# A change to a kernel

A Trainium2 kernel in Tile. Each change is traced through the code before it is run; then its result is given, and at the end why.

## The inputs

From the reference program:

~~~python
D_MODEL = 1024
BATCH = 1
SEQ = 1024
DEPTH = 1
ATT_HEADS = 8
ATT_KV_HEADS = 2
ATT_HEAD_DIM = 64
ATT_GROUP = ATT_HEADS // ATT_KV_HEADS
WINDOW = 128
ATT_BLOCK = 128
RET_HEADS = 4
RET_KEY_DIM = 128
RET_VAL_DIM = 256
RET_CHUNK = 128
D_FF = -(-8 * D_MODEL // (3 * 256)) * 256
EPS = 1e-6
ATT_Q_W = ATT_HEADS * ATT_HEAD_DIM
ATT_KV_W = ATT_KV_HEADS * ATT_HEAD_DIM
RET_QK_W = RET_HEADS * RET_KEY_DIM
RET_V_W = RET_HEADS * RET_VAL_DIM
IN_WIDTHS = (ATT_Q_W, ATT_KV_W, ATT_KV_W, RET_QK_W, RET_QK_W, RET_V_W, RET_V_W, D_MODEL, D_MODEL)
D_IN = sum(IN_WIDTHS)
kernel_name = "hybrid_swa_sink_alibi_retention_gated_swiglu"
_drawn_inputs = setup_inputs
def setup_inputs(seed: int = 0) -> dict:
    key = jax.random.key(seed)
    ks = jax.random.split(key, 16)
    f32 = jnp.float32
    def w(k, shape, fan_in):
        return jax.random.normal(k, shape, f32) * (fan_in ** -0.5)
    return {
        "x": jax.random.normal(ks[0], (BATCH, SEQ, D_MODEL), f32),
        "norm_mix": 1.0 + 0.02 * jax.random.normal(ks[1], (DEPTH, D_MODEL), f32),
        "w_in": w(ks[2], (DEPTH, D_MODEL, D_IN), D_MODEL),
        "att_sinks": 0.5 * jax.random.normal(ks[3], (DEPTH, ATT_HEADS), f32),
        "ret_gn_gain": 1.0 + 0.02 * jax.random.normal(ks[4], (DEPTH, RET_V_W), f32),
        "w_att_o": w(ks[5], (DEPTH, ATT_Q_W, D_MODEL), ATT_Q_W),
        "w_ret_o": w(ks[6], (DEPTH, RET_V_W, D_MODEL), RET_V_W),
        "w_out": w(ks[7], (DEPTH, D_MODEL, D_MODEL), D_MODEL),
        "norm_ffn": 1.0 + 0.02 * jax.random.normal(ks[8], (DEPTH, D_MODEL), f32),
        "w_gate": w(ks[9], (DEPTH, D_MODEL, D_FF), D_MODEL),
        "w_up": w(ks[10], (DEPTH, D_MODEL, D_FF), D_MODEL),
        "w_down": w(ks[11], (DEPTH, D_FF, D_MODEL), D_FF),
        "final_norm": 1.0 + 0.02 * jax.random.normal(ks[12], (D_MODEL,), f32),
    }
def setup_inputs(seed=0):
    import zlib
    import numpy as np
    out = dict(_drawn_inputs(seed))
    spreads = {}
    factors = {'norm_mix': 3.416,
     'att_sinks': 35.392,
     'ret_gn_gain': 8.0,
     'norm_ffn': 12.333,
     'final_norm': 8.352}
    for name, (base, spread) in spreads.items():
        noise = np.random.default_rng([zlib.crc32(name.encode()), seed]).standard_normal(out[name].shape)
        drawn = base * np.exp(spread * noise) if base else spread * noise
        out[name] = __import__('jax').numpy.asarray(drawn.astype(out[name].dtype))
    for name, factor in factors.items():
        out[name] = (out[name] * factor).astype(out[name].dtype)
    return out
~~~

## The kernel

This version passes the check below. Parts that the changes do not touch are left out, as marked.

~~~python
from contextlib import ExitStack
import numpy as np
import concourse.bass as bass
import concourse.tile as tile
from concourse import mybir
from concourse.masks import make_identity
from concourse._compat import with_exitstack
F32 = mybir.dt.float32
F32R = mybir.dt.float32r
AF = mybir.ActivationFunctionType
ALU = mybir.AluOpType
P = 128
S = 1024
D = 1024
FF = 2816
KD = D // P
NH = 2
HT = S // NH
NB = S // P
NF = FF // P
EPS = 1e-6
@with_exitstack
def trunk(ctx, tc, xT, gmix, gffn, ggn, gfin, sinks, w_in, w_rv, w_att_o, w_ret_o, w_out,
          w_gate, w_up, w_down, c_bias, c_bias0, c_mask, c_mT, c_dt, c_dq, c_dk, outT):
# ... lines 25 to 27 left out
    const = ctx.enter_context(tc.tile_pool(name="const", bufs=1))
    sm = ctx.enter_context(tc.tile_pool(name="sm", bufs=3))
    up = ctx.enter_context(tc.tile_pool(name="up", bufs=NSLOT))
    wst = ExitStack()
    wp = wst.enter_context(tc.tile_pool(name="wp", bufs=4))
    dr = ctx.enter_context(tc.tile_pool(name="dr", bufs=1, space=bass.MemoryType.DRAM))
    pj = ctx.enter_context(tc.tile_pool(name="pj", bufs=4, space=bass.MemoryType.PSUM))
    pa = ctx.enter_context(tc.tile_pool(name="pa", bufs=4, space=bass.MemoryType.PSUM))
    def ut(name, dt=F32):
        return up.tile([P, HT], dt, tag="u", name=name)
    def bank(name):
        return pj.tile([P, 512], F32, tag="pj", name=name)
    def abank(name):
        return pa.tile([P, 512], F32, tag="pa", name=name)
    def cload(src, name, pool=None, dt=F32):
        t = (pool or const).tile(list(src.shape), dt, name=name)
        nc.gpsimd.dma_start(t, src)
        return t
    gmix_s = const.tile([P, KD], F32, name="gmix_s")
    nc.scalar.dma_start(gmix_s, gmix)
    ident = const.tile([P, P], F32, name="ident")
    make_identity(nc, ident)
    ones = const.tile([P, 1], F32, name="ones")
    nc.gpsimd.memset(ones, 1.0)
    mhalf = const.tile([P, 4], F32, name="mhalf")
    nc.gpsimd.memset(mhalf, -0.5)
    d_m1 = dr.tile([KD, NH, P, HT], F32, name="d_m1")
# ... lines 55 to 61 stand in the diff
        nc.scalar.copy(out=hi, in_=raw)
        low(lo, raw, hi, eng)
    def wpart(w, a, b=1024, eng=None):
        hi, lo, raw, src = w
        c = slice(a, min(b, src.shape[1]))
        nc.sync.dma_start(raw[:, c], src[:, c])
        split(raw[:, c], hi[:, c], lo[:, c], eng)
    def wload(src, name, defer=False):
        if len(src.shape) == 3:
            src = src.rearrange("p k c -> p (k c)")
        n = src.shape[1]
        raw = wp.tile([P, 1024], F32, tag="raw", name=name + "_r", bufs=2)
        hi = wp.tile([P, 1024], F32R, tag="whi", name=name + "_h")
        lo = wp.tile([P, 1024], F32R, tag="wlo", name=name + "_l")
        w = hi, lo, raw, src
        if not defer:
            wpart(w, 0)
        return w
    def mm3(ps, wh, wl, xh, xl, start, stop):
        nc.tensor.matmul(ps, lhsT=wh, rhs=xh, start=start, stop=False)
        nc.tensor.matmul(ps, lhsT=wh, rhs=xl, start=False, stop=False)
        nc.tensor.matmul(ps, lhsT=wl, rhs=xh, start=False, stop=stop)
    def proj_half(w, X, half, nk, name):
        wh, wl = w[:2]
        ps = bank(name)
        for k in range(nk):
            c = slice(k * P, (k + 1) * P)
            xh, xl = X[k][half]
            mm3(ps, wh[:, c], wl[:, c], xh, xl, k == 0, k == nk - 1)
        return ps
    def gained(src, g, name):
        hi = ut(name + "_h", F32R)
        lo = ut(name + "_l", F32R)
        nc.scalar.activation(hi, src, AF.Copy, scale=g)
        nc.vector.scalar_tensor_tensor(out=lo, in0=src, scalar=g, in1=hi.bitcast(F32), op0=ALU.mult, op1=ALU.subtract)
        return hi, lo
    def square_acc(acc, src, first, name):
        if first:
            nc.scalar.activation(acc, src, AF.Square)
        else:
# ... lines 102 to 114 stand in the diff
        nc.gpsimd.tensor_tensor(out=r, in0=r, in1=mhalf[:, :nb], op=ALU.pow)
        return r
    def rstd_bcast(r, n, name, bank=bank):
        nb = n // P
        psb = bank(name + "_b")
        for t in range(nb):
            nc.tensor.matmul(psb[:, t * P:(t + 1) * P], lhsT=r[:, t:t + 1].broadcast_to([P, P]), rhs=ident,
                             start=True, stop=True)
        return psb[:, :n]
    xv = xT.rearrange("(k p) (h c) -> k h p c", p=P, h=NH)
    ov = outT.rearrange("(k p) c -> k p c", p=P)
    wz = const.tile([P, 256], mybir.dt.bfloat16, name="wz")
    nc.vector.memset(wz, 0.0)
    pw = abank("warm")
    for a in range(18):
        nc.tensor.matmul(pw[:, :256], lhsT=wz[:, :P], rhs=wz, start=True, stop=True)
    hT = [[None, None] for _ in range(KD)]
    bc1 = [wp.tile([P, HT], F32, name=f"bc1{a}", bufs=1) for a in range(NH)]
    rn = const.tile([P, NB], F32, name="rn")
    wk = wload(w_in[U_AK], "wak", defer=True)
    wv = wload(w_in[U_AV], "wav", defer=True)
    wpart(wk, 0, 256)
    xs = [[None, None] for _ in range(KD)]
    lastx = [None]
    def xload(k, half):
        t = ut(f"x{k}{half}")
        lastx[0] = nc.sync.dma_start(t, xv[k, half])
        xs[k][half] = t
        hT[k][half] = gained(t, gmix_s[:, k:k + 1], f"z{k}{half}")
    def kv_step(ps, w, k, half):
        c = slice(k * P, (k + 1) * P)
        xh, xl = hT[k][half]
        mm3(ps, w[0][:, c], w[1][:, c], xh, xl, k == 0, k == KD - 1)
    W = {}
    pk_, pv_, accs = [], [], []
    region = ExitStack()
    region.enter_context(tc.manual_schedule(engines={mybir.EngineType.SP}))
    for half in range(NH):
        pk_.append(bank(f"ak_p{half}"))
        pv_.append(abank(f"av_p{half}"))
        for k in range(KD):
# ... lines 156 to 166 left out
            else:
                kv_step(pv_[half], wv, k, half)
                if k == 5:
                    rr = [rstd_sum([accs[0]], HT, "rs10", rn[:, 0:4], abank)]
# ... lines 171 to 173 left out
        if half == 1:
            after = ExitStack()
            after.enter_context(tc.issue_after(getattr(lastx[0], "ins", lastx[0])))
            W["q", 0] = wload(w_in[U_AQ], "waq0")
            region.close()
        acc = ut(f"ssq{half}")
        for k in range(KD):
            square_acc(acc, xs[k][half], k == 0, f"sq{k}{half}")
        accs.append(acc)
    gffn_s = cload(gffn, "gffn_s")
    ggn_s = cload(ggn, "ggn_s")
    gfin_s = cload(gfin, "gfin_s")
    sink_s = cload(sinks, "sink_s")
    dk_s = cload(c_dk, "dk_s")
    def times_rstd(out, ps, half, scale=None):
        if scale is None:
# ... lines 190 to 193 left out
    def store(dst, t):
        nc.scalar.dma_start(dst, t)
# ... lines 196 to 203 left out
    with tc.tile_pool(name="kp", bufs=1) as kp:
# ... lines 205 to 262 left out
        def s1(i, half, n2):
# ... lines 264 to 268 left out
            for m in range(2):
# ... lines 270 to 272 left out
                lo = P if n == 0 else 0
# ... lines 274 to 293 left out
            js = slice(4 * n2, 4 * n2 + 4)
# ... lines 295 to 313 left out
        def s2(i, half, n2):
            pt = abank(f"pt{i}{half}{n2}")
            for c in range(4):
                cs = slice(c * P, (c + 1) * P)
                nc.tensor.transpose(pt[:, cs], U[i, half][2][n2][:, cs], ident)
            pair = []
            for d in range(2):
# ... lines 321 to 324 left out
                hi = ut(f"pmh{i}{half}{n2}{d}", F32R)
                lo = ut(f"pml{i}{half}{n2}{d}", F32R)
# ... lines 327 to 329 left out
        def s3(i, half, n2):
            if n2 == 0:
                att[i][half] = ut(f"ath{i}{half}", F32R), ut(f"atl{i}{half}", F32R)
            ah, al = att[i][half]
            po = abank(f"po{i}{half}{n2}")
            for m in range(2):
# ... lines 336 to 338 left out
                for d in ds_:
                    b = n - d
                    bs = slice((b % 4) * P, (b % 4 + 1) * P)
# ... lines 342 to 345 left out
            cs = slice(n2 * 256, (n2 + 1) * 256)
# ... lines 347 to 396 left out
        for half in range(NH):
# ... lines 398 to 405 left out
    RT = {}
# ... lines 407 to 411 left out
        ps = proj_half(W["r" + which, h], hT, half, KD, f"r{which}_p{h}{half}")
# ... lines 413 to 415 left out
    def rv_chunk(h, c2):
        if c2 == 0:
            W["rv", h] = [wload(w_rv[h, s], f"wrv{h}{s}") for s in range(2)]
        ps = bank(f"rv_p{h}{c2}")
        vh = ut(f"rvh{h}{c2}", F32R)
        vl = ut(f"rvl{h}{c2}", F32R)
        for cc in range(2):
            t = 2 * c2 + cc
            oc = slice(cc * 256, (cc + 1) * 256)
            tt = slice((t % 4) * P, (t % 4 + 1) * P)
            for kk in range(KD):
                wh, wl = W["rv", h][kk // 4][:2]
                c = slice((kk % 4) * 256, (kk % 4 + 1) * 256)
                xh, xl = hT[kk][t // 4]
# ... lines 430 to 439 left out
    def r1(h, half):
        qT, kT = RT["q", h, half], RT["k", h, half]
        pk = abank(f"pk{h}{half}")
        ps = abank(f"rs{h}{half}")
        for c in range(4):
            cs = slice(c * P, (c + 1) * P)
            nc.tensor.transpose(pk[:, cs], kT[:, cs], ident)
        for c in range(4):
            cs = slice(c * P, (c + 1) * P)
# ... lines 449 to 452 left out
        hl = ut(f"sTh{h}{half}", F32R), ut(f"sTl{h}{half}", F32R)
# ... lines 454 to 457 left out
        hl = ut(f"qdh{h}{half}", F32R), ut(f"qdl{h}{half}", F32R)
        split(qd, *hl)
        RT["qd", h, half] = hl
    def vch(h, c):
        vh, vl = RT["v", h, c // 2]
        cs = slice((c % 2) * 256, (c % 2 + 1) * 256)
        return vh[:, cs], vl[:, cs]
    def r2a(h, half):
        kh, kl = RT["kn", h, half]
        for c2 in range(2):
            pst = abank(f"rst{h}{half}{c2}")
            cs_ = [c for c in (4 * half + 2 * c2, 4 * half + 2 * c2 + 1) if c < NB - 1]
            for c in cs_:
                cs = slice((c % 4) * P, (c % 4 + 1) * P)
# ... lines 472 to 484 left out
    def r2b(h, half):
        sh, sl = RT["s", h, half]
        qh, ql = RT["qd", h, half]
        ys = []
        for c2 in range(2):
# ... lines 490 to 492 left out
            for cc in range(2):
                c = 4 * half + 2 * c2 + cc
                cs = slice((c % 4) * P, (c % 4 + 1) * P)
# ... lines 496 to 514 left out
    def r3(h, half):
        ys = RT["y", h, half]
        for f in range(2):
            pt = abank(f"yt{h}{half}{f}")
            for c in range(4):
                nc.tensor.transpose(pt[:, c * P:(c + 1) * P],
                                    ys[c // 2][:, (c % 2) * 256 + f * P:(c % 2) * 256 + (f + 1) * P], ident)
            t = ut(f"on{h}{f}{half}")
            nc.scalar.activation(t, pt, AF.Copy, scale=ggn_s[:, 2 * h + f:2 * h + f + 1])
            store(d_on[2 * h + f, half], t)
    ret = [[None, None] for _ in range(KD)]
    def rg_chunk(b, half):
        if half == 0:
            W["rg", b] = wload(w_in[U_RG + b], f"wrg{b}")
        ps = proj_half(W["rg", b], hT, half, KD, f"rg_p{b}{half}")
        on = ut(f"onr{b}{half}")
# ... lines 531 to 534 left out
        nc.vector.tensor_tensor(out=s, in0=s, in1=on, op=ALU.mult)
        hl = ut(f"reh{b}{half}", F32R), ut(f"rel{b}{half}", F32R)
        split(s, *hl)
        ret[b][half] = hl
    def proj_chunks(h):
        c = [lambda w=w, hf=hf: rqk_chunk(h, hf, w) for w in ("q", "k") for hf in range(NH)]
# ... lines 541 to 543 left out
    rest = [lambda b=b, hf=hf: rg_chunk(b, hf) for b in range(KD) for hf in range(NH)]
    for h in range(4):
# ... lines 546 to 549 left out
        for half in range(NH):
            r1(h, half)
            fl.pop(0)()
            r2a(h, half)
            fl.pop(0)()
            r2b(h, half)
            fl.pop(0)()
            if h == 3:
                fl.pop(0)()
            r3(h, half)
            if h < 3:
                fl.pop(0)()
    for f in rest[8:]:
        f()
    mT = [[None, None] for _ in range(KD)]
    for b in range(KD):
        w = wload(w_ret_o[b], f"wro{b}")
        for half in range(NH):
# ... lines 568 to 573 left out
            nc.vector.tensor_tensor(out=sg, in0=ps, in1=sg, op=ALU.mult)
            nc.vector.tensor_tensor(out=m1, in0=m1, in1=sg, op=ALU.add)
            hl = ut(f"mh{b}{half}", F32R), ut(f"ml{b}{half}", F32R)
            split(m1, *hl)
            mT[b][half] = hl
    gf_ = gffn_s
    hn = [[None, None] for _ in range(KD)]
    bc2 = [ut(f"bc2{half}") for half in range(NH)]
    accs2 = []
    x2t = [[None, None] for _ in range(KD)]
    WO = {}
    def wo_x(b, half):
        t = ut(f"x2{b}{half}")
        nc.sync.dma_start(t, xv[b, half])
        x2t[b][half] = t
    def wo_w(b, half):
        r = fraw(w_out[b].rearrange("p k c -> p (k c)"), f"wout{b}{half}_r")
        WO[b, half] = [fsplit(r[:, c:c + 512], f"wout{b}{half}{c}") for c in (0, 512)]
    def wo_mm(b, half):
        ps = bank(f"wo_p{b}{half}")
        for k in range(KD):
            wh, wl = WO[b, half][k // 4]
# ... lines 596 to 601 stand in the diff
        nc.vector.tensor_tensor(out=t, in0=WO.pop((b, half)), in1=t, op=ALU.add)
        store(d_x2[b, half], t)
        if b == 0:
            accs2.append([ut(f"ssq2{half}")])
        if b < KD - 2:
            square_acc(accs2[half][0], t, b == 0, f"sq2{b}{half}")
        else:
            accs2[half].append(ut(f"sq2{b}{half}"))
            nc.scalar.activation(accs2[half][-1], t, AF.Square)
    def normed(b, half):
        t = x2t[b][half]
        nc.vector.scalar_tensor_tensor(out=t, in0=t, scalar=gf_[:, b:b + 1], in1=bc2[half],
                                       op0=ALU.mult, op1=ALU.mult)
        hn[b][half] = t
    def bc2_store(half, r):
        nc.scalar.copy(out=bc2[half], in_=rstd_bcast(r, HT, f"rs2{half}"))
    NJ = KD // 2
    X7 = {q: [None] * NJ for q in ("b11", "b21", "b22", "t1", "t2", "t3", "t4")}
    def xhi(q, j, t):
        hl = ut(f"X{q}{j}h", F32R), ut(f"X{q}{j}l", F32R)
        nc.scalar.copy(out=hl[0], in_=t)
        X7[q][j] = hl
    def xlo(q, j, t):
        low(X7[q][j][1], t, X7[q][j][0])
    wst.close()
# ... lines 627 to 639 stand in the diff
        t = fr.tile([P, 512], F32, tag="fsum", name=name, bufs=4)
        nc.vector.tensor_tensor(out=t, in0=a, in1=b, op=ALU.add)
        return t
    E = mybir.EngineType
    manual = ExitStack()
    manual.enter_context(tc.manual_schedule(engines={E.DVE, E.Activation, E.Pool, E.SP}))
    steps, at = [], {}
    def ahead(k, f):
        at.setdefault(max(k, 0), []).append(f)
    for half in range(NH):
        for b in range(KD):
            k = len(steps)
            ahead(k - 3, lambda b=b, half=half: wo_x(b, half))
# ... lines 653 to 671 stand in the diff
        def raw(self, key):
            c = slice(0, 1024) if key[:2] == "ra" else slice(1024, 2048)
            self.s[key] = fraw(self.src[:, c], f"{self.name}_{key}")
        def cut(self, key, src):
            self.s[key] = fsplit(src, f"{self.name}_{key}")
        def add(self, key, a, b):
            self.s[key] = fsum(a, b, f"{self.name}_{key}")
        def done(self, r, c, t):
            if self.gate:
                s = ut(f"fs{self.p}{r}{c}") if (r, c) == (0, 0) else t
                nc.scalar.activation(s, t, AF.Silu)
                SIL[self.p, r, c] = s
# ... lines 684 to 690 stand in the diff
            b = {2: 1, 3: 5}.get(k, k)
            if get:
# ... lines 693 to 699 stand in the diff
            if k == 1:
                s["p1"] = ut(n + "_p1")
                nc.scalar.copy(out=s["p1"], in_=s["b", 1])
# ... lines 703 to 712 stand in the diff
                t = ut(f"{n}_c{k}")
                if k == 5:
                    tt(out=t, in0=s["m"], in1=s["b", 5], op=ALU.subtract)
                elif k == 4:
                    tt(out=t, in0=s["m"], in1=s["b", 4], op=ALU.add)
                else:
                    tt(out=t, in0=s["b", 5], in1=s["n"], op=ALU.subtract)
                self.done(r, c, t)
        def prep(self, k, rb):
            s = self.s
            if k == 1:
                self.cut("a11", s[rb][:, A11])
            elif k == 2:
                self.cut("a12", s[rb][:, A12])
            elif k == 6:
                self.cut("w2", s["s2"])
            elif k == 7:
                self.cut("w3", s["s3"])
            elif k == 5:
                self.cut("w1", s["s1"])
            elif k == 4:
# ... lines 734 to 736 left out
        def sums(self, k, rb):
            s = self.s
            if k == 1:
                self.add("s1", s["ra"][:, A21], s["ra"][:, A22])
            elif k == 2:
                self.add("s2", s["s1"], s[rb][:, A11])
            elif k == 3:
                self.add("s3", s["ra"][:, A21], s[rb][:, A11])
            else:
                self.add("s4", s["s2"], s[rb][:, A12])
    units = [Unit(w[p], f"f{k}{p}", p, k == "g") for p in range(NF // 2) for w, k in ((w_gate, "g"), (w_up, "u"))]
    NFILL, LEAD = 8, 6
    fsteps = []
    for i in range(NFILL):
        fsteps.append((units[i], 1))
        if i > 0:
            fsteps.append((units[i - 1], 2))
    fsteps.append((units[NFILL - 1], 2))
    for i, u in enumerate(units):
        fsteps += [(u, k) for k in ((6, 7, 5, 4, 3) if i < NFILL else (1, 6, 2, 7, 5, 4, 3))]
    for k, (u, q) in enumerate(fsteps, NWO):
        steps.append((lambda u=u, q=q: u.mm(q), lambda u=u, q=q: u.evac(q)))
        full = u not in units[:NFILL]
        rb = "rb" if full else "rc"
        if q == 1:
            ahead(k - LEAD - 3, lambda u=u: u.raw("rb"))
            if full:
                ahead(k - LEAD - 2, lambda u=u: u.raw("ra"))
                for d, i in ((1, 1), (0, 2), (-1, 3), (-3, 4)):
                    ahead(k - LEAD - d, lambda u=u, i=i: u.sums(i, "rb"))
        if q == 6 and not full:
            ahead(k - LEAD - 4, lambda u=u: u.raw("ra"))
            ahead(k - LEAD - 3, lambda u=u: u.raw("rc"))
            for d, i in ((2, 1), (1, 2), (0, 3), (-2, 4)):
                ahead(k - LEAD - d, lambda u=u, i=i: u.sums(i, "rc"))
        ahead(k - LEAD, lambda u=u, q=q, rb=rb: u.prep(q, "rb" if q in (1, 2) else rb))
    class Items:
        def __init__(self):
            self.l, self.due, self.i = [], [], 0
        def add(self, f):
            self.l.append(f)
        def split(self, q, j, t, d=2):
            n = len(self.l)
            self.due += [(n + d - 1, lambda: xhi(q, j, t())), (n + d + 1, lambda: xlo(q, j, t()))]
        def take(self, n):
            for _ in range(n):
                for f in [f for i, f in self.due if i <= self.i]:
                    f()
                self.due = [(i, f) for i, f in self.due if i > self.i]
                if self.l:
                    self.l.pop(0)()
# ... lines 788 to 792 left out
    for b in range(KD):
        late0.add(lambda b=b: normed(b, 0))
        late0.split("b21" if b % 2 else "b11", b // 2, lambda b=b: hn[b][0])
    T = [[[None] for _ in range(5)] for _ in range(NJ)]
    for j in range(NJ):
        e0, o0, e1, o1 = [lambda j=j, d=d, h=h: hn[2 * j + d][h] for h in range(NH) for d in range(2)]
        t1, t2, t3, t4 = [lambda j=j, i=i: T[j][i][0] for i in range(1, 5)]
        late1.add(lambda j=j: normed(2 * j, 1))
        late1.add(lambda j=j: normed(2 * j + 1, 1))
        late1.add(lambda j=j, a=e0, b=e1: tt2(T[j][1], None, a, b, ALU.subtract))
        late1.add(lambda j=j, a=o1, b=t1: tt2(T[j][2], f"t2_{j}", a, b, ALU.add))
        late1.split("t2", j, t2)
    for j in range(NJ):
        e0, o0, e1, o1 = [lambda j=j, d=d, h=h: hn[2 * j + d][h] for h in range(NH) for d in range(2)]
        t1, t2, t3, t4 = [lambda j=j, i=i: T[j][i][0] for i in range(1, 5)]
        late1.add(lambda j=j, a=e1, b=o1: tt2(T[j][3], None, a, b, ALU.subtract))
        late1.split("t3", j, t3)
        late1.split("t1", j, t1, 3)
    for j in range(NJ):
        e0, o0, e1, o1 = [lambda j=j, d=d, h=h: hn[2 * j + d][h] for h in range(NH) for d in range(2)]
        t1, t2, t3, t4 = [lambda j=j, i=i: T[j][i][0] for i in range(1, 5)]
# ... lines 814 to 960 stand in the diff
    dist = np.where(j <= i, i - j, i + P - j)
    bias = np.zeros((4, P, 2, P), np.float32)
    bias0 = np.zeros((4, P, 2, P), np.float32)
    for a in range(4):
        for g in range(2):
            slope = 2.0 ** -(4 * g + a + 1)
            bias[a, :, g] = -slope * dist
            bias0[a, :, g] = np.where(j <= i, -slope * dist, -1e30)
    mask = np.broadcast_to((j > i)[:, None, :], (P, 2, P)).astype(np.int32)
    mT = np.stack([(j >= i), (j < i)], 1).astype(np.float32)
    dt = np.zeros((P, 4, P), np.float32)
    dq = np.zeros((P, 4, P), np.float32)
# ... lines 973 to 981 left out
def _units(w, cols):
    k = w.shape[0] // P
    n = w.shape[1] // cols
    return w.reshape(k, P, n, cols).transpose(2, 1, 0, 3)
def _quads(w):
    k, n = w.shape[0] // (2 * P), w.shape[1] // (2 * P)
    q = w.reshape(k, 2, P, n, 2, P).transpose(3, 2, 4, 1, 0, 5)[:, :, ::-1]
    return q.reshape(n, P, 4 * k * P)
def _half_units(w, cols):
    u = _units(w, cols)
    n, _, k, _ = u.shape
    return u.reshape(n, P, 2, k // 2, cols).transpose(0, 2, 1, 3, 4)
def _layout(i):
    f = {k: np.asarray(v) for k, v in i.items()}
    W = f["w_in"][0]
# ... lines 997 to 999 left out
    win = np.concatenate([_units(m, P) for m in (ak, av, aq[:, perm], gr, ga, rq, rk, rg)])
    bias, bias0, mask, mT, dt, dq, dk = _consts()
    col = lambda v: v.reshape(-1, P).T
    return {
        "xT": f["x"].reshape(S, D).T,
        "gmix": col(f["norm_mix"][0]),
        "gffn": col(f["norm_ffn"][0]),
        "ggn": col(f["ret_gn_gain"][0]),
        "gfin": col(f["final_norm"]),
        "sinks": np.broadcast_to(f["att_sinks"], (P, 8)),
        "w_in": win,
        "w_rv": _half_units(rv, 256),
        "w_att_o": _units(f["w_att_o"][0][perm], P),
        "w_ret_o": _units(f["w_ret_o"][0], P),
# ... lines 1014 to 1020 stand in the diff
    import concourse.bacc as bacc
    from concourse.bass_utils import run_bass_kernel_spmd
    nc = bacc.Bacc("TRN2", target_bir_lowering=False, num_devices=1)
    arrays, args = {}, []
    for name, a in _layout(inputs).items():
        a = np.ascontiguousarray(a)
        arrays[f"in_{name}_dram"] = a
        args.append(nc.dram_tensor(f"in_{name}_dram", a.shape, mybir.dt.from_np(a.dtype), kind="ExternalInput").ap())
    out = nc.dram_tensor("out_0_dram", (D, S), F32, kind="ExternalOutput").ap()
    with tile.TileContext(nc) as tc:
        with tc.manual_schedule(engines={mybir.EngineType.PE}):
            trunk(tc, *args, out)
    r = run_bass_kernel_spmd(nc, [arrays], core_ids=[0])
    return np.ascontiguousarray(r.results[0]["out_0_dram"].T).reshape(1, S, D)
~~~

## The check

Each version is built for the chip and then run in the instruction-level simulator with its race detector on. The run must end, and the outputs must be finite and agree with the reference within bounds. A version can fail by a data race, a semaphore race, a deadlock, NaN or inf, wrong values, a read of memory that it has not written, or a refusal by the build. The simulator fills memory that was never written with NaN and refuses most reads of bytes that still belong to an earlier tile. Tile gives a tile its slot at its first write; tiles of one tag take their slots in the order in which the code first writes them, while other ready work may be reordered; a deadlock over slots is found when the kernel is built.

## Change 1, to the kernel above

~~~diff
--- before.py
+++ after.py
@@ -55,7 +55,8 @@
     d_gr = dr.tile([KD, NH, P, HT], F32, name="d_gr")
     d_on = dr.tile([KD, NH, P, HT], F32, name="d_on")
     d_x2 = dr.tile([KD, NH, P, HT], F32, name="d_x2")
-    d_a = dr.tile([NF, NH, P, HT], F32, name="d_a")
+    d_X = dr.tile([7, NF // 2, P, HT], F32, name="d_X")
+    d_S = dr.tile([2, KD // 2, P, NF // 2 * P], F32, name="d_S")
     def low(out, raw, hi, eng=None):
         (eng or nc.vector).tensor_tensor(out=out, in0=raw, in1=hi.bitcast(F32), op=ALU.subtract)
     def split(raw, hi, lo, eng=None):
@@ -102,13 +103,22 @@
             sq = ut(name)[:, :src.shape[1]]
             nc.scalar.activation(sq, src, AF.Square)
             nc.gpsimd.tensor_tensor(out=acc, in0=acc, in1=sq, op=ALU.add)
+    between = []
+    def tick():
+        if between:
+            between.pop(0)()
+    def rstd_mms(accs, n, name, bank=bank):
+        pss = bank(name + "_s")
+        return pss, [lambda t=t, a=a, acc=acc: nc.tensor.matmul(
+            pss[:, t:t + 1], lhsT=acc[:, t * P:(t + 1) * P], rhs=ones, start=a == 0, stop=a == len(accs) - 1,
+            skip_group_check=True) for t in range(n // P) for a, acc in enumerate(accs)]
     def rstd_sum(accs, n, name, r=None, bank=bank):
+        pss, mms = rstd_mms(accs, n, name, bank)
+        for f in mms:
+            f()
+        return rstd_end(pss, n, name, r)
+    def rstd_end(pss, n, name, r=None):
         nb = n // P
-        pss = bank(name + "_s")
-        for t in range(nb):
-            for a, acc in enumerate(accs):
-                nc.tensor.matmul(pss[:, t:t + 1], lhsT=acc[:, t * P:(t + 1) * P], rhs=ones,
-                                 start=a == 0, stop=a == len(accs) - 1)
         if r is None:
             r = sm.tile([P, 4], F32, tag="rstd", name=name + "_r")[:, :nb]
         nc.vector.tensor_scalar(out=r, in0=pss[:, :nb], scalar1=1.0 / D, scalar2=EPS, op0=ALU.mult, op1=ALU.add)
@@ -596,6 +606,8 @@
             c = slice(k % 4 * P, (k % 4 + 1) * P)
             xh, xl = mT[k][half]
             mm3(ps, wh[:, c], wl[:, c], xh, xl, k == 0, k == KD - 1)
+            tick()
+            tick()
         WO[b, half] = ps
     def wo_evac(b, half):
         t = x2t[b][half]
@@ -627,13 +639,16 @@
     fst = ExitStack()
     fr = fst.enter_context(tc.tile_pool(name="fr", bufs=1, reuse_waits="tile"))
     fw = fst.enter_context(tc.tile_pool(name="fw", bufs=1, reuse_waits="tile"))
+    fx = fst.enter_context(tc.tile_pool(name="fx", bufs=1, reuse_waits="tile"))
+    def wt(name):
+        return fx.tile([P, HT], F32, tag="wt", name=name, bufs=NWT)
     def fraw(src, name):
         t = fr.tile([P, 1024], F32, tag="fraw", name=name, bufs=4)
         nc.sync.dma_start(t, src)
         return t
     def fsplit(src, name):
-        hi = fw.tile([P, 512], F32R, tag="fwh", name=name + "_h", bufs=10)
-        lo = fw.tile([P, 512], F32R, tag="fwl", name=name + "_l", bufs=10)
+        hi = fw.tile([P, 512], F32R, tag="fwh", name=name + "_h", bufs=8)
+        lo = fw.tile([P, 512], F32R, tag="fwl", name=name + "_l", bufs=8)
         split(src, hi, lo)
         return hi, lo
     def fsum(a, b, name):
@@ -653,19 +668,38 @@
             ahead(k - 2, lambda b=b, half=half: wo_w(b, half))
             steps.append((lambda b=b, half=half: wo_mm(b, half), lambda b=b, half=half: wo_evac(b, half)))
     NWO = len(steps)
-    def product(ps, w, q, start, stop):
-        for j in range(NJ):
-            xh, xl = X7[q][j]
+    def product(ps, w, xs, start, stop):
+        for j, (xh, xl) in enumerate(xs):
             c = slice(j * P, (j + 1) * P)
-            nc.tensor.matmul(ps, lhsT=w[0][:, c], rhs=xh, start=start and j == 0, stop=False,
-                             skip_group_check=True)
-            nc.tensor.matmul(ps, lhsT=w[0][:, c], rhs=xl, start=False, stop=False, skip_group_check=True)
-            nc.tensor.matmul(ps, lhsT=w[1][:, c], rhs=xh, start=False, stop=stop and j == NJ - 1,
-                             skip_group_check=True)
+            for i, (a, x) in enumerate(((0, xh), (0, xl), (1, xh))):
+                nc.tensor.matmul(ps, lhsT=w[a][:, c], rhs=x, start=start and j == 0 and i == 0,
+                                 stop=stop and j == len(xs) - 1 and i == 2, skip_group_check=True)
+                tick()
     A21, A22 = slice(0, 512), slice(512, 1024)
     A11, A12 = A21, A22
-    SIL = {}
+    SIL, AT = {}, {}
     held, now = [], [0]
+    QN = ["b11", "b21", "t2", "t3", "t4", "t1", "b22"]
+    def keep(q, p, t, d):
+        held.append((now[0] + d, lambda: store(d_X[QN.index(q), p], t)))
+    def again(p):
+        t = ut(f"a0{p}")
+        nc.sync.dma_start(t, d_X[0, p])
+        AT[p, 0, 0] = t
+    def token_sums(p, i):
+        if i == 0:
+            t1, t3 = wt(f"a1{p}"), AT[p, 0, 1]
+            nc.vector.tensor_tensor(out=t1, in0=AT[p, 0, 0], in1=t3, op=ALU.subtract)
+            nc.vector.tensor_tensor(out=t3, in0=t3, in1=AT[p, 1, 1], op=ALU.subtract)
+            AT[p, "t1"] = t1
+            keep("t1", p, t1, 2)
+            keep("t3", p, t3, 2)
+        else:
+            t2, t4 = wt(f"a2{p}"), AT[p, 1, 0]
+            nc.vector.tensor_tensor(out=t2, in0=AT[p, 1, 1], in1=AT[p, "t1"], op=ALU.add)
+            nc.vector.tensor_tensor(out=t4, in0=t4, in1=t2, op=ALU.subtract)
+            keep("t2", p, t2, 2)
+            keep("t4", p, t4, 2)
     class Unit:
         def __init__(self, src, name, p, gate):
             self.src, self.name, self.p, self.gate, self.s = src, name, p, gate, {}
@@ -684,7 +718,14 @@
             else:
                 s = SIL.pop((self.p, r, c))
                 nc.vector.tensor_tensor(out=s, in0=t, in1=s, op=ALU.mult)
-                held.append((now[0] + 3, lambda: store(d_a[2 * self.p + r, c], s)))
+                AT[self.p, r, c] = s
+                if (r, c) == (1, 1) and 2 * self.p < NFILL:
+                    held.append((now[0], lambda: again(self.p)))
+                if (r, c) != (0, 1):
+                    keep({(0, 0): "b11", (1, 1): "b22", (1, 0): "b21"}[r, c], self.p, s, 3)
+                else:
+                    for i in range(2):
+                        held.append((now[0] + 1 + i, lambda i=i: token_sums(self.p, i)))
         def mm(self, k):
             s, n = self.s, self.name
             get = {1: bank, 6: abank, 7: abank, 5: bank, 4: abank}.get(k)
@@ -693,7 +734,7 @@
                 s["b", k] = get(f"{n}_{k}")
             w, q = {1: ("a11", "b11"), 2: ("a12", "b21"), 3: ("w4", "b22"), 4: ("a22", "t4"), 5: ("w1", "t1"),
                     6: ("w2", "t2"), 7: ("w3", "t3")}[k]
-            product(s["b", b], s[w], q, k not in (2, 3), True)
+            product(s["b", b], s[w], X7[q], k not in (2, 3), True)
         def evac(self, k):
             s, n = self.s, self.name
             tt = nc.vector.tensor_tensor
@@ -703,10 +744,10 @@
             elif k == 2:
                 self.done(0, 0, s["b", 1])
             elif k == 6:
-                s["n"] = ut(n + "_n")
+                s["n"] = s["p1"]
                 tt(out=s["n"], in0=s["b", 6], in1=s["p1"], op=ALU.subtract)
             elif k == 7:
-                s["m"] = ut(n + "_m")
+                s["m"] = wt(n + "_m")
                 tt(out=s["m"], in0=s["n"], in1=s["b", 7], op=ALU.add)
             else:
                 r, c = {5: (1, 1), 4: (1, 0), 3: (0, 1)}[k]
@@ -814,147 +855,232 @@
         late1.add(lambda j=j, a=o0, b=t2: tt2(T[j][4], None, a, b, ALU.subtract))
         late1.split("t4", j, t4)
         late1.split("b22", j, o1, 3)
-    r2 = [None, None]
+    NG, NM = NF // 2, KD // 2
+    PIECES = [range(0, 4), range(4, 8), range(8, 11)]
+    STAGES = list(zip((1, 2, 6, 7, 4, 5, 3), QN))
+    ND = len(steps)
+    XD = {q: [None] * NG for q in QN}
+    XR, DW, DB, SB = {}, {}, {}, {}
+    x2 = [[None, None] for _ in range(KD)]
+    blk = lambda i: slice(i * NG * P, (i + 1) * NG * P)
+    W21, W22, W11, W12 = [w_down[:, :, blk(i)] for i in range(4)]
+    def x_load(q, j):
+        if (q, j) == ("b11", NG - 1):
+            XR[q, j] = AT[j, 0, 0]
+            return
+        t = ut(f"r{q}{j}")
+        nc.sync.dma_start(t, d_X[QN.index(q), j])
+        XR[q, j] = t
+    def x_hi(q, j):
+        hl = ut(f"D{q}{j}h", F32R), ut(f"D{q}{j}l", F32R)
+        nc.scalar.copy(out=hl[0], in_=XR[q, j])
+        XD[q][j] = hl
+    def x_lo(q, j):
+        low(XD[q][j][1], XR.pop((q, j)), XD[q][j][0])
+    def dw_raw(k, m, pc):
+        js = PIECES[pc]
+        n = len(js) * P
+        c = slice(js[0] * P, js[0] * P + n)
+        a = fr.tile([P, 1024], F32, tag="fraw", name=f"dr{k}{m}{pc}", bufs=4)
+        src = {1: [W11], 2: [W12], 6: [W21, W22], 7: [W21, W11], 4: [W22], 5: [d_S[0]], 3: [d_S[1], W12]}[k]
+        for i, w in enumerate(src):
+            nc.sync.dma_start(a[:, i * 512:i * 512 + n], w[m, :, c])
+        r = [a[:, i * 512:i * 512 + n] for i in range(len(src))]
+        if k == 6:
+            b = fr.tile([P, 1024], F32, tag="fraw", name=f"ds{k}{m}{pc}", bufs=4)
+            nc.sync.dma_start(b[:, :n], W11[m, :, c])
+            r.append(b[:, :n])
+        DW[k, m, pc] = r
+    def dw_sum(k, m, pc):
+        r = DW[k, m, pc]
+        c = slice(PIECES[pc][0] * P, (PIECES[pc][-1] + 1) * P)
+        for i in range(1, len(r)):
+            t = fr.tile([P, 512], F32, tag="fsum", name=f"dt{k}{m}{pc}{i}", bufs=4)[:, :len(PIECES[pc]) * P]
+            nc.vector.tensor_tensor(out=t, in0=r[0], in1=r[i], op=ALU.add)
+            r[0] = t
+            if k == 6:
+                held.append((now[0] + 2, lambda i=i, t=t: store(d_S[i - 1, m, :, c], t)))
+    def dw_cut(k, m, pc):
+        r = DW.pop((k, m, pc))[0]
+        n = len(PIECES[pc]) * P
+        hi = fw.tile([P, 512], F32R, tag="fwh", name=f"dwh{k}{m}{pc}", bufs=8)[:, :n]
+        lo = fw.tile([P, 512], F32R, tag="fwl", name=f"dwl{k}{m}{pc}", bufs=8)[:, :n]
+        split(r, hi, lo)
+        SB[k, m, pc] = hi, lo
+    def d_mm(k, q, m, pc, cs):
+        b = {2: 1, 3: 5}.get(k, k)
+        if pc == 0 and k not in (2, 3):
+            DB[b, m] = (bank if b in (1, 5) else abank)(f"d{b}_{m}")
+        xs_ = [(h[:, cs], l[:, cs]) for h, l in (XD[q][j] for j in PIECES[pc])]
+        product(DB[b, m][:, cs], SB[k, m, pc], xs_, pc == 0 and k not in (2, 3), pc == 2)
+    def x2load(b, half):
+        t = ut(f"y{b}{half}")
+        nc.sync.dma_start(t, d_x2[b, half])
+        x2[b][half] = t
+    N_, acc3 = {}, [None, None]
+    def d_square(t, half):
+        if acc3[half] is None:
+            acc3[half] = ut(f"ssq3{half}")
+            square_acc(acc3[half], t, True, "")
+        else:
+            square_acc(acc3[half], t, False, f"sq3{half}")
+    def d_evac(k, m, cs):
+        tt = nc.vector.tensor_tensor
+        ps = DB[{2: 1, 3: 5}.get(k, k), m]
+        x11, x12, x21, x22 = x2[2 * m][0], x2[2 * m][1], x2[2 * m + 1][0], x2[2 * m + 1][1]
+        if k == 1:
+            N_[m] = ut(f"dn{m}")
+            nc.scalar.copy(out=N_[m], in_=ps)
+        elif k == 2:
+            tt(out=x11, in0=ps, in1=x11, op=ALU.add)
+            d_square(x11, 0)
+        elif k == 6:
+            tt(out=N_[m], in0=ps, in1=N_[m], op=ALU.subtract)
+            tt(out=x12, in0=x12, in1=N_[m], op=ALU.subtract)
+        elif k == 7:
+            tt(out=N_[m], in0=ps, in1=N_[m], op=ALU.add)
+            tt(out=x21, in0=x21, in1=N_[m], op=ALU.add)
+            tt(out=x22, in0=x22, in1=N_[m], op=ALU.add)
+        elif k == 4:
+            tt(out=x21, in0=ps, in1=x21, op=ALU.add)
+            d_square(x21, 0)
+        elif k == 5:
+            tt(out=x22, in0=x22, in1=ps, op=ALU.subtract)
+            d_square(x22, 1)
+        else:
+            tt(out=x12[:, cs], in0=ps[:, cs], in1=x12[:, cs], op=ALU.add)
+            if cs == FULL:
+                d_square(x12, 1)
+            else:
+                sq = ut(f"sq3l{m}{cs.start}")[:, :256]
+                nc.scalar.activation(sq, x12[:, cs], AF.Square)
+                sq3.setdefault(cs.start, []).append(sq)
+    FULL, LOW, HIGH = slice(0, HT), slice(0, 256), slice(256, HT)
+    sq3 = {}
+    for si, (k, q) in enumerate(STAGES):
+        runs = [(m, FULL) for m in range(NM)]
+        if k == 3:
+            runs = [(0, FULL), (1, FULL), (2, LOW), (3, LOW), (2, HIGH), (3, HIGH)]
+        for ri, (m, cs) in enumerate(runs):
+            for pc in range(3):
+                t = len(steps)
+                i = 3 * ri + pc
+                if cs != HIGH:
+                    ahead(t - LEAD - (3 if k == 6 else 2), lambda a=(k, m, pc): dw_raw(*a))
+                    ahead(t - LEAD - 1, lambda a=(k, m, pc): dw_sum(*a))
+                    ahead(t - LEAD, lambda a=(k, m, pc): dw_cut(*a))
+                if si + 1 < len(STAGES) and i < NG:
+                    nq = STAGES[si + 1][1]
+                    ahead(t, lambda a=(nq, i): x_load(*a))
+                    ahead(t + 2, lambda a=(nq, i): x_hi(*a))
+                    ahead(t + 3, lambda a=(nq, i): x_lo(*a))
+                if pc == 0:
+                    for b, half in {2: [(0, 0)], 6: [(0, 1)], 7: [(1, 0), (1, 1)]}.get(k, []):
+                        ahead(t - 1, lambda b=2 * m + b, half=half: x2load(b, half))
+                steps.append((lambda a=(k, q, m, pc, cs): d_mm(*a),
+                              (lambda a=(k, m, cs): d_evac(*a)) if pc == 2 else lambda: None))
+    for j in range(NG):
+        ahead(ND - 6 + j // 3, lambda j=j: x_load("b11", j))
+        ahead(ND - 5 + j // 3, lambda j=j: x_hi("b11", j))
+        ahead(ND - 4 + j // 3, lambda j=j: x_lo("b11", j))
+    def finish(psb, half, cs, bs, post=held):
+        n = cs.stop - cs.start
+        o = ut(f"o{bs[0]}{half}{cs.start}").rearrange("p (b c) -> p b c", c=n)
+        for d, b in enumerate(bs):
+            nc.vector.scalar_tensor_tensor(out=o[:, d], in0=x2[b][half][:, cs], scalar=gfin_s[:, b:b + 1],
+                                           in1=psb, op0=ALU.mult, op1=ALU.mult)
+        f = lambda: out_dma(nc.sync, o, half, cs, bs)
+        if post is None:
+            f()
+        else:
+            post.append((now[0] + 1, f))
+    def out_dma(eng, o, half, cs, bs):
+        step = bs[1] - bs[0] if len(bs) > 1 else 1
+        c0 = half * HT + cs.start
+        eng.dma_start(ov[bs[0]:bs[-1] + 1:step, :, c0:c0 + cs.stop - cs.start].rearrange("b p c -> p b c"), o[:, :len(bs)])
+    pre, post = {}, {}
+    def stats(k, accs, n, name, use, bank=bank, gap=1):
+        box = []
+        def q():
+            box.append(rstd_mms(accs(), n, name, bank))
+            between.extend(box[0][1])
+        def e():
+            while between:
+                tick()
+            box.append(rstd_end(box[0][0], n, name))
+        pre.setdefault(k, []).append(q)
+        post.setdefault(k, []).append(e)
+        post.setdefault(k + gap, []).append(lambda: use(box[1]))
+    stats(KD + 1, lambda: accs2[0], HT, "rs20", lambda r: bc2_store(0, r))
+    stats(NWO + 1, lambda: accs2[1], HT, "rs21", lambda r: bc2_store(1, r))
+    fin = []
+    def fin_half0(r):
+        psb = rstd_bcast(r, HT, "rs30", abank)
+        fin.extend([lambda b=b: finish(psb, 0, FULL, [b]) for b in range(KD)])
+    def fin_low(r):
+        psb = rstd_bcast(r, 256, "rs31", abank)
+        fin.extend([lambda b=b: finish(psb, 1, LOW, [b, b + 2]) for b in (0, 1, 4, 5)])
+    NL = len(steps)
+    K4 = ND + 5 * 12
+    stats(K4 + 3, lambda: [acc3[0]], HT, "rs30", fin_half0, abank)
+    stats(NL - 5, lambda: [acc3[1][:, LOW]] + sq3[0], 256, "rs31", fin_low, abank)
     for k, (mm, evac) in enumerate(steps):
         now[0] = k
         for f in at.get(k, []):
             f()
+        for f in pre.get(k, []):
+            f()
         mm()
         evac()
-        if k == KD + 1:
-            r2[0] = rstd_sum(accs2[0], HT, "rs20")
-        if k == KD + 2:
-            bc2_store(0, r2[0])
+        for f in post.get(k, []):
+            f()
         if k >= KD + 2:
             late0.take(3)
-        if k == NWO + 1:
-            r2[1] = rstd_sum(accs2[1], HT, "rs21")
-        if k == NWO + 2:
-            bc2_store(1, r2[1])
         if k >= NWO + 2:
             late1.take(3)
-        while held and (held[0][0] <= k or k == len(steps) - 1):
-            held.pop(0)[1]()
+        if fin and (k >= NL - 4 or k % 2):
+            fin.pop(0)()
+        due = [f for d, f in held if d <= k]
+        held[:] = [(d, f) for d, f in held if d > k]
+        for f in due:
+            f()
+    n = 256
+    ys = {}
+    for b in (3, 5, 7):
+        y = ut(f"fy{b}")[:, :n]
+        nc.scalar.activation(y, x2[b][1][:, HIGH], AF.Copy, scale=gfin_s[:, b:b + 1])
+        ys[b] = y
+    nb = n // P
+    sqs = [acc3[1][:, HIGH]] + sq3[256]
+    pss = [abank(f"rs3l{t}") for t in range(nb)]
+    r = sm.tile([P, 4], F32, tag="rstd", name="rs3l_r")[:, :nb]
+    for a, acc in enumerate(sqs):
+        for t in range(nb):
+            nc.tensor.matmul(pss[t][:, :1], lhsT=acc[:, t * P:(t + 1) * P], rhs=ones,
+                             start=a == 0, stop=a == len(sqs) - 1)
+    for t in range(nb):
+        nc.vector.tensor_scalar(out=r[:, t:t + 1], in0=pss[t][:, :1], scalar1=1.0 / D, scalar2=EPS,
+                                op0=ALU.mult, op1=ALU.add)
+    nc.gpsimd.tensor_tensor(out=r, in0=r, in1=mhalf[:, :nb], op=ALU.pow)
+    for f in fin:
+        f()
+    for _, f in held:
+        f()
+    psb = rstd_bcast(r, n, "rs3l", abank)
+    rb = ut("rb3")[:, :n]
+    nc.scalar.copy(out=rb, in_=psb)
+    finish(psb, 1, HIGH, [0, 2], None)
+    finish(psb, 1, HIGH, [4, 6], None)
+    finish(psb, 1, HIGH, [1], None)
+    for bs in ([3], [5, 7]):
+        o = ut(f"o3l{bs[0]}").rearrange("p (b c) -> p b c", b=2)
+        for d, b in enumerate(bs):
+            nc.gpsimd.tensor_tensor(out=o[:, d], in0=ys[b], in1=rb, op=ALU.mult)
+        out_dma(nc.scalar, o, 1, HIGH, bs)
     manual.close()
     fst.close()
-    ar = ctx.enter_context(tc.tile_pool(name="ar", bufs=8, reuse_waits="tile"))
-    wp = ctx.enter_context(tc.tile_pool(name="wp2", bufs=4, reuse_waits="tile"))
-    x2 = [[None, None] for _ in range(KD)]
-    def x2load(b, half):
-        t = ut(f"y{b}{half}")
-        nc.sync.dma_start(t, d_x2[b, half])
-        x2[b][half] = t
-    def aload(f, halves=range(NH)):
-        res = []
-        for half in halves:
-            t = ar.tile([P, HT], F32, tag="ar", name=f"ar{f}{half}", bufs=8)
-            nc.sync.dma_start(t, d_a[f, half])
-            hl = ut(f"fah{f}{half}", F32R), ut(f"fal{f}{half}", F32R)
-            split(t, *hl)
-            res.append(hl)
-        return res
-    def down(n_, w, aT, b, c0, n, name):
-        half = c0 // HT
-        cs = slice(c0 % HT, c0 % HT + n)
-        ps = abank(f"d_p{name}{b}{c0}")[:, :n]
-        for j in range(n_):
-            ah, al = aT[j][half]
-            wh, wl = w(j)
-            mm3(ps, wh, wl, ah[:, cs], al[:, cs], j == 0, j == n_ - 1)
-        t = x2[b][half][:, cs]
-        nc.vector.tensor_tensor(out=t, in0=ps, in1=t, op=ALU.add)
-        return t
-    def finish(psb, c0, n, b0, nb, dma=None):
-        half = c0 // HT
-        cs = slice(c0 % HT, c0 % HT + n)
-        o = ut(f"o{b0}{c0}").rearrange("p (b c) -> p b c", c=n)
-        for d in range(nb):
-            nc.vector.scalar_tensor_tensor(out=o[:, d], in0=x2[b0 + d][half][:, cs], scalar=gfin_s[:, b0 + d:b0 + d + 1],
-                                           in1=psb, op0=ALU.mult, op1=ALU.mult)
-        nc.sync.dma_start(ov[b0:b0 + nb, :, c0:c0 + n].rearrange("b p c -> p b c"), o[:, :nb])
-    f0 = 0
-    for size in GROUPS:
-        fs = list(range(f0, f0 + size))
-        f0 += size
-        if f0 == size:
-            aT = [aload(f, (0,)) + [None] for f in fs]
-            for half in range(NH):
-                for b in range(KD):
-                    w = wload(w_down[b, :, fs[0]:fs[-1] + 1, :], f"wd{f0}{b}{half}")
-                    x2load(b, half)
-                    down(size, lambda j: [x[:, j * P:(j + 1) * P] for x in w[:2]], aT, b, half * HT, HT, str(f0))
-                    if half == 0 and b < size:
-                        aT[b][1] = aload(fs[b], (1,))[0]
-            continue
-        aT = [aload(f) for f in fs]
-        if fs[-1] < NF - 1:
-            for b in range(KD):
-                w = wload(w_down[b, :, fs[0]:fs[-1] + 1, :], f"wd{f0}{b}")
-                for half in range(NH):
-                    down(size, lambda j: [x[:, j * P:(j + 1) * P] for x in w[:2]], aT, b, half * HT, HT, str(f0))
-            continue
-        wd = []
-        for f in fs:
-            raw, hi, lo = [wp.tile([P, 1024], F32 if g == "raw" else F32R, tag=g, name=f"wl{f}{g}", bufs=2 if g == "raw" else 4)
-                           for g in ("raw", "whi", "wlo")]
-            nc.sync.dma_start(raw.rearrange("p (b c) -> p b c", c=P), w_down[:, :, f, :].rearrange("b p c -> p b c"))
-            split(raw, hi, lo)
-            wd.append((hi, lo))
-        pend, late = None, []
-        for c0, n in ((0, HT), (HT, 256), (HT + 256, 256)):
-            acc = ut(f"ssq3{c0}")[:, :n]
-            sqs = [acc]
-            for b in range(KD):
-                t = down(size, lambda j: [x[:, b * P:(b + 1) * P] for x in wd[j][:2]], aT, b, c0, n, str(f0))
-                if b < KD - 2:
-                    square_acc(acc, t, b == 0, f"sq3{b}{c0}")
-                else:
-                    sq = ut(f"sq3{b}{c0}")[:, :n]
-                    nc.scalar.activation(sq, t, AF.Square)
-                    sqs.append(sq)
-                if pend and b == 3:
-                    pr = rstd_sum(pend[0], pend[2], f"rs3{pend[1]}")
-                if pend and b == 5:
-                    psb = rstd_bcast(pr, pend[2], f"rs3{pend[1]}")
-                    w = min(HT // pend[2], 2)
-                    late += [(psb, pend[1], pend[2], bb, w) for bb in range(0, KD, w)]
-                if late and b < KD - 1:
-                    finish(*late.pop(0))
-                    if late and n == HT:
-                        finish(*late.pop(0))
-            pend = sqs, c0, n
-        c0 = HT + 256
-        ys = []
-        for b in (5, 6, 7):
-            y = ut(f"fy{b}")[:, :n]
-            nc.scalar.activation(y, x2[b][NH - 1][:, HT - n:], AF.Copy, scale=gfin_s[:, b:b + 1])
-            ys.append(y)
-        nb = n // P
-        pss = [bank(f"rs3l{t}") for t in range(nb)]
-        r = sm.tile([P, 4], F32, tag="rstd", name="rs3l_r")[:, :nb]
-        for a, acc in enumerate(sqs):
-            for t in range(nb):
-                nc.tensor.matmul(pss[t][:, :1], lhsT=acc[:, t * P:(t + 1) * P], rhs=ones,
-                                 start=a == 0, stop=a == len(sqs) - 1)
-        for t in range(nb):
-            nc.vector.tensor_scalar(out=r[:, t:t + 1], in0=pss[t][:, :1], scalar1=1.0 / D, scalar2=EPS,
-                                    op0=ALU.mult, op1=ALU.add)
-        nc.gpsimd.tensor_tensor(out=r, in0=r, in1=mhalf[:, :nb], op=ALU.pow)
-        while late:
-            finish(*late.pop(0))
-        psb = rstd_bcast(r, n, f"rs3{c0}")
-        rb = ut("rb3")[:, :n]
-        nc.scalar.copy(out=rb, in_=psb)
-        finish(psb, c0, n, 0, 2)
-        finish(psb, c0, n, 2, 2)
-        finish(psb, c0, n, 4, 1)
-        for b0, w in ((5, 1), (6, 2)):
-            o = ut(f"o3l{b0}").rearrange("p (b c) -> p b c", b=2)
-            for d in range(w):
-                nc.gpsimd.tensor_tensor(out=o[:, d], in0=ys[b0 - 5 + d], in1=rb, op=ALU.mult)
-            nc.scalar.dma_start(ov[b0:b0 + w, :, c0:c0 + n].rearrange("b p c -> p b c"), o[:, :w])
 NSLOT = 70
-GROUPS = [7, 6, 6, 3]
+NWT = 4
 def _consts():
     i = np.arange(P)[:, None]
     j = np.arange(P)[None, :]
@@ -1014,7 +1140,7 @@
         "w_out": _units(f["w_out"][0], P),
         "w_gate": _quads(f["w_gate"][0]),
         "w_up": _quads(f["w_up"][0]),
-        "w_down": _units(f["w_down"][0], P),
+        "w_down": _quads(f["w_down"][0]),
         "c_bias": bias, "c_bias0": bias0, "c_mask": mask, "c_mT": mT, "c_dt": dt, "c_dq": dq, "c_dk": dk,
     }
 def kernel(**inputs):
~~~

### Trace

1. The hunks in order:
   - DRAM `d_a` becomes `d_X` [7,11,128,512] and `d_S` [2,4,128,1408].
   - `rstd_sum` is split into `rstd_mms` and `rstd_end`, with `between`/`tick`.
   - `wo_mm` ticks twice per k.
   - A new pool `fx` (tag `wt`, 4 bufs) appears, and `fwh`/`fwl` go from 10 to 8 bufs.
   - `product` takes a list of operands.
   - `keep`, `again` and `token_sums` store and combine gated tiles.
   - `Unit.evac` reuses `p1` for `n` and puts `m` in `wt`.
   - The down projection becomes seven products over 4 column pairs in 3 pieces, appended to `steps`. It uses `fraw`, `fsum`, `fwh`, `fwl`, `pj`, `pa` and `u`.
   - The final norm is moved into the step loop and its tail.
   - `w_down` is laid out by `_quads`.

2. Are the algebra and the layout right? `_quads` on (2816,1024) gives k=11, n=4. With the column half reversed, the blocks are W21, W22, W11, W12 of 1408 columns each, as `blk` reads them. `t1 = b11-b12`, `t3 = b12-b22`, `t2 = b22+t1`, `t4 = b21-t2` come out of `token_sums`. With N = a11·b11, `n = (a21+a22+a11)t2 - N` and `m = n + (a21+a11)t3`, three outputs follow: `m + a22·t4` = a21·b11+a22·b21, `m - s1·t1` = a21·b12+a22·b22, and `s1·t1 + s4·b22 - n` = a11·b12+a12·b22. `d_evac` forms exactly these. For k=3, `s4 = s2 + W12` comes from `d_S[1]`, and for k=5 `s1` comes from `d_S[0]`; i=1 stores s1 at index 0 and i=2 stores s2 at index 1. The values are right.

3. Space: `wt` adds 4 × 2048 = 8192 bytes per partition, while two tags lose 2 × 2048 each, 8192 bytes. The sum is unchanged.

4. PSUM: k=1 holds four `pj` banks until k=2's evacuation, and k=5 holds four until k=3. Stages 6, 7 and 4 take `pa`. The k=2 and k=3 matmuls have start=False, so they add where the start matmul of that bank left the bits set. The Trainium skill states that such a matmul accumulates where the bit is set. The ten tile budget of two four-bank tags is kept.

5. Do 8 `fwh` slots stall fatally at the seam between wo and Unit? At step NWO-3 the code has wo tiles of three steps (6) and f0 to f3 (4), ten in all. The cut of f3 waits for two tiles of wo step NWO-3. Those are released by PE's matmuls of that step, which need only tiles cut at step NWO-5 and banks evacuated earlier. PE does not sit behind the blocked Activation copy, so this is a stall and no cycle.

6. `fraw` (4 slots) in stage 6: each step takes two tiles at t-9 and the sum is at t-7. The sum of step s+7 is registered before the raw of s+9, so 2+2 tiles fit. At the seam with stage 2 five are wanted. The SP load then waits for a cut of a stage-2 piece, whose inputs were loaded earlier on SP. It is released.

7. `fsum` (4 slots) in stage 6. `dw_sum` makes two tiles per piece:
   `t = fr.tile([P, 512], F32, tag="fsum", ..., bufs=4)`, and each is kept for a store: `held.append((now[0] + 2, lambda ...: store(d_S[i - 1, m, :, c], t))`. `store` is `nc.scalar.dma_start`, on the Activation queue. Held items run at the end of step s+2, after `mm()`, `evac()` and the `post` items.
   Count steps from ND: k=1 is 0 to 11, k=2 is 12 to 23, k=6 is 24 to 35. The sum of step t is in `at[t-7]`, since LEAD is 6.
   - Step 17: sum(24), two tiles, stored at the end of 19.
   - Step 18: sum(25), two tiles, stored at the end of 20. All four slots are taken.
   - Step 19: sum(26) on VectorE needs the tiles of step 17, so it waits for stores at the end of step 19.
   - Step 20: sum(27) needs the tiles of step 18, so it waits for stores at the end of step 20.

8. Can Activation reach the stores of step 19 while VectorE waits? Step 19 is k=2, m=2, pc=1, so its evacuation is `lambda: None`. Its cut(25) is registered before sum(26), because registrations go up in t, and so are its `x_hi`/`x_lo`. No Activation instruction of step 19 between there and the store needs a later VectorE result. Step 19 passes, as a stall.

9. The same question for step 20: it is k=2, m=2, pc=2, so `d_evac` runs
   `tt(out=x11, in0=ps, in1=x11, op=ALU.add)` on VectorE, then `d_square(x11, 0)`. That goes through `square_acc` with first False, which issues `nc.scalar.activation(sq, src, AF.Square)` on Activation.
   - VectorE order: cut(26), sum(27), then the add into x11. Functions of `at[20]` precede `evac()`.
   - Activation order: copy of cut(26), Square of x11, then stores of step 18's two tiles.
   - sum(27) needs a slot. Live are 18a, 18b, 19a and 19b. 19a and 19b are stored only at the end of 21; 18a and 18b only after Activation's stores at the end of 20.
   - Those stores stand behind Square, Square waits for the add, and the add stands behind sum(27).

   This is a closed wait of VectorE on Activation and Activation on VectorE.

10. Could the store go ahead of Square? The loop runs under `tc.manual_schedule(engines={E.DVE, E.Activation, E.Pool, E.SP})`, entered as `manual` and closed only after the tail. Read as its name and use suggest, those queues keep code order. The Trainium skill has ScalarE and VectorE as strict FIFO, so an instruction already queued is not overtaken. Could 18b be released by another route? Its cut is at step 19, but its store at the end of 20 is also a reader, so no. Could an older tile leave a fifth slot? `bufs=4` at every use of the tag says no.

11. Remaining places. `x_load("b11", 10)` takes `AT[10, 0, 0]` directly, which the last up unit wrote. `d_X` reads follow stores through Tile's DRAM tile dependencies. In k=3, HIGH reuses `SB` of m=2 and 3, six tiles in eight slots with no later cut. In the tail, `sq3[0]` has two entries by NL-5, since the LOW evacuations are at NL-10 and NL-7. `tick` groups run with `skip_group_check`, each column starting and stopping in turn. The full `u` tag sum depends on left-out lines and is not formed.

12. Weighing: the values, layout and banks close. The `fsum` cycle of step ND+20 is set by code order on two in-order queues, with no timing in it, so it is met whenever those queues hold program order. A step of the same kind would come at ND+23. The forecast is a deadlock over slots, most likely found at the build; the remaining doubt is whether the manual schedule may move the store ahead of the Square.

Verdict before the run: it deadlocks (chance of passing: 24 in 100).

### Result

The version deadlocked.

~~~text
DeadlockException: Deadlock detected!
Tile dt6101_11636 (needed by I-11637, InstTensorTensor from kernel.py::899) is waiting for a slot of tag 'fsum' of pool 'fr' (bufs=4); all of that tag's slots are held by dt6011_11570, dt6012_11572, dt6021_11601, dt6022_11603.
Tile dr612_11640 (needed by I-11641, InstDMACopy from kernel.py::887) is waiting for a slot of tag 'fraw' of pool 'fr' (bufs=4); all of that tag's slots are held by dr610_11574, dr611_11605, ds610_11577, ds611_11608.
If the tiles on a line above must be live at the same time, raise bufs= for their tag or give some of them another tag.
  line 1156, in kernel: with tile.TileContext(nc) as tc:
~~~

## Trying a fix

Step 9 of the trace found this fault: `dt6101` is its sum(27), `dt6011` and `dt6012` are 18a and 18b, `dt6021` and `dt6022` are 19a and 19b. The wait of `dr612` for `fraw` follows from it. The stores must precede the next-but-one sum.

~~~diff
--- before.py
+++ after.py
@@ -900,5 +900,5 @@
             r[0] = t
             if k == 6:
-                held.append((now[0] + 2, lambda i=i, t=t: store(d_S[i - 1, m, :, c], t)))
+                held.append((now[0] + 1, lambda i=i, t=t: store(d_S[i - 1, m, :, c], t)))
     def dw_cut(k, m, pc):
         r = DW.pop((k, m, pc))[0]
~~~

Tiles summed at step T-2 are cut during T-1 and stored at its end, so every release precedes the sum of step T in code: two pairs fit in `bufs=4`, at ND+20 and ND+23 alike. No space is added. The `fraw` seam needs a fifth tile at ND+16, but waits only for cut(23), whose inputs are loaded already. The remaining risk is a fault later in the down projection or the tail, hidden so far; the counts of `u`, `fwh` and `pa` there appear to fit. Chance of passing: 83 in 100.

The patched version passed the check.

The run confirms that the one-step delay removes the `fsum` deadlock and that no later fault fails the check; the patched version was not run on a chip. The patch cures the fault rather than quieting the check. It adds no wait and keeps the change whole, giving up one step of slack between each sum and its store. No other printed place needs the same mend. That the count of `u` fits rests in part on left-out lines, as step 11 says; the pass bears it out.

## Why change 1 failed

A tile keeps its slot until its last reader is done. Where queues keep code order, a reader that frees a slot must not stand behind work that waits for the slot's next user. The rule follows from the message and the code. Before the change no store read an `fsum` tile: those tiles had as readers only sums and cuts of the weights, never a held Activation store behind an evacuation.

On a chip. The build stops while the instructions are being ordered, so no program exists and nothing reaches a chip.

The trace in hindsight. Step 9 decided it, and step 7's count of the held stores holds with it.

False step: step 4, "The ten tile budget of two four-bank tags is kept": `pj` and `pa` have four banks each, so the budget is eight.

Step 10 read the meaning of `tc.manual_schedule` from its name; the deadlock supports that Activation and VectorE kept code order. Step 8's stall at ND+19 also agrees, since no tile of the piece before those two is among the holders. The likely stalls at the seams in steps 5 and 6 were no cycle: the patched version keeps those lines and passed.

To carry over. When a tile's last use stands on an in-order queue, list what the same queue must run before it at each step, and check whether any of it waits, directly or through other work, for the slot's next user or for work queued behind that user.
